# A change to a kernel

A Trainium2 kernel in raw Bass. Each change is traced through the code before it is run; then its result is given, and at the end why.

## The inputs

From the reference program:

~~~python
D_MODEL = 1024
BATCH = 1
SEQ = 256
DEPTH = 1
CTX_LEN = 256
GRID_W = 64
GLA_HEADS = 4
GLA_DK = 128
GLA_DV = 256
GLA_RANK = 16
GLA_TAU = 16.0
GLA_CHUNK = 64
GLA_QK = GLA_HEADS * GLA_DK
GLA_V = GLA_HEADS * GLA_DV
RET_HEADS = 4
RET_DK = 128
RET_DV = 256
RET_CHUNK = 128
RET_QK = RET_HEADS * RET_DK
RET_V = RET_HEADS * RET_DV
ROPE_BASE = 10000.0
N_GROUPS = 4
EXPERTS_PER_GROUP = 8
N_EXPERTS = N_GROUPS * EXPERTS_PER_GROUP
TOP_K = 2
EXPERT_FF = 256
MOE_BLOCK = 128
NORM_EPS = 1e-6
IN_SPLITS = (GLA_QK, GLA_QK, GLA_V, GLA_V, GLA_RANK, GLA_RANK,
             RET_QK, RET_QK, RET_V, RET_V, D_MODEL, D_MODEL)
IN_WIDTH = sum(IN_SPLITS)
HEAD_DIM = 64
ROPE_THETA = 10000.0
EPS = 1e-6
ATTN_SCALE = HEAD_DIM ** -0.5
Q_BLOCK = 128
DSA_HEADS = 8
DSA_Q_RANK = 256
DSA_KV_RANK = 128
IDX_HEADS = 8
IDX_DIM = 64
IDX_SCALE = IDX_HEADS ** -0.5 * IDX_DIM ** -0.5
DSA_TOPK_MAX = 256
NSA_HEADS = 8
NSA_KV_HEADS = 2
NSA_GROUP = NSA_HEADS // NSA_KV_HEADS
CMP_BLOCK = 32
def setup_inputs(seed=0):
    out = dict(first_inputs(seed))
    for name, value in second_inputs(seed + 1).items():
        if name != "x":
            out[name + "_2"] = value
    return out
def setup_inputs(seed=0):
    import zlib
    import numpy as np
    out = dict(_drawn_inputs(seed))
    spreads = {}
    factors = {'b_router_group': 8.0,
     'b_router_expert': 2.759,
     'norm1_g_2': 2.772,
     'dsa_cq_g_2': 3.261,
     'dsa_ckv_g_2': 8.0,
     'idx_k_ln_g_2': 3.867,
     'idx_k_ln_b_2': 4.706,
     'dsa_qn_g_2': 8.0,
     'dsa_kn_g_2': 8.0,
     'nsa_cmp_pe_2': 8.0,
     'nsa_qn_g_2': 8.0,
     'nsa_kn_g_2': 8.0,
     'norm2_g_2': 8.0,
     'mem_norm_g_2': 8.0,
     'xq_norm_g_2': 8.0,
     'xk_norm_g_2': 8.0,
     'norm3_g_2': 9.602}
    for name, (base, spread) in spreads.items():
        noise = np.random.default_rng([zlib.crc32(name.encode()), seed]).standard_normal(out[name].shape)
        drawn = base * np.exp(spread * noise) if base else spread * noise
        out[name] = __import__('jax').numpy.asarray(drawn.astype(out[name].dtype))
    for name, factor in factors.items():
        out[name] = (out[name] * factor).astype(out[name].dtype)
    return out
~~~

## The kernel

This version passes the check below. Parts that the changes do not touch are left out, as marked.

~~~python
import numpy as np
import concourse.bass as bass
from concourse import mybir
from contextlib import ExitStack
F32 = mybir.dt.float32
U32 = mybir.dt.uint32
ALU = mybir.AluOpType
ACT = mybir.ActivationFunctionType
AX = mybir.AxisListType
P = 128
L = 256
NT = L // P
D = 1024
KD = D // P
HEADS, DK, DV = 4, 128, 256
RANK = 16
TAU = 16.0
EPS = 1e-6
# ... lines 19 to 21 left out
CAP = 64
# ... lines 23 to 32 left out
XH, XD = 4, 128
FF2 = 4096
TW = 2048
TC = TW // KD
RING = 6
NB = 4
# ... lines 39 to 96 left out
class Count:
    def __init__(self):
        self.n = 0
    def one(self):
# ... lines 101 to 107 stand in the diff
def offsets(table):
    at, where = 0, {}
# ... lines 110 to 115 left out
def plan():
    sums, freed = [], []
    def tile(*names):
        sums.extend(names)
        freed.append(("sum", len(sums)))
# ... lines 121 to 163 left out
    sums.extend(f"h2{k}" for k in range(4))
    sums.extend(["rt", "rank"])
# ... lines 166 to 172 stand in the diff
    tile("qd0", "qd1", "qi0", "qi1")
    sums.append("kvd")
    tile("ck0", "ck1")
    tile("cv0", "cv1")
    sums.extend(f"hT{n}" for n in TURNS)
    sums.append("kcT")
    sums.extend(f"cp{n}" for n in range(4))
    sums.extend(["co0", "co1"])
# ... lines 181 to 199 stand in the diff
    rowat, nrow = offsets(ROWS)
    st = ExitStack()
    with st:
        def sb(name, shape):
            return st.enter_context(nc.sbuf_tensor(name, shape, F32))
        def sem(name):
            return st.enter_context(nc.semaphore(name))
        ring = sb("ring", [P, RING, TW])
        consts = sb("consts", [P, nconst])
# ... lines 209 to 218 left out
        ss = sb("ss", [P, 4])
        ms = sb("ms", [P, 4])
        rt = sb("rt", [P, 4])
        rs = sb("rs", [P, 4])
# ... lines 223 to 228 left out
        memkv = sb("memkv", [P, 2048])
        over_i = st.enter_context(nc.sbuf_tensor("over_i", [P, 1], mybir.dt.int32))
        pool_mark = sb("pool_mark", [P, 1])
        warm = sb("warm", [P, 16])
        hms = sb("hms", [P, 64])
        hrt = sb("hrt", [P, 64])
# ... lines 235 to 240 stand in the diff
        def col(name, k):
            return cols[:, colat[name][0] + k:colat[name][0] + k + 1]
        def cols_of(name):
            return cols[:, colat[name][0]:colat[name][0] + colat[name][1]]
# ... lines 245 to 254 left out
        ident, ones = C("ident"), C("ones")
        hl = hTl[:, :].rearrange("p (k t) -> p k t", k=KD)
        hc = hTc[:, :].rearrange("p (k t) -> p k t", k=KD)
        QK, V, ST, FA, LC, LL, CX, SC, GT = 0, 4096, 8192, 12288, 14336, 16384, 18432, 24576, 25600
        xr = region(FA, 4, D)
        junk = region(ST, D)
# ... lines 261 to 278 left out
        g1bc, g2bc = region(V, D), region(V + 1024, D)
        ada2 = region(LL, 4 * TC)
        tmp = [region(V + 3072, 512), region(V + 3584, 512)]
        yT = region(ST, KD, L)
        hlat = region(ST + 2048, NT, D)
        xn2 = region(QK, NT, D)
# ... lines 285 to 288 left out
        sil_hid = region(LC + 512, 512)
        hT_PT = region(LC + 1024, 384)
        xgs = [region(ST, KD, 4 * CAP), region(FA, KD, 4 * CAP)]
        ysb = region(LC + 2560, D)
# ... lines 293 to 309 left out
        h1T = region(FA, KD, L)
        PC = 1792
        p2 = region(LC, NT, PC)
        R = region(17920, NT, 36, HD)
# ... lines 314 to 328 left out
        tm = [region(8576, 512), region(9088, 512)]
# ... lines 330 to 341 left out
        xn3 = region(4608, NT, D)
        hT3 = region(FA, KD, L)
        qx, qxT = region(22528, NT, 512), region(23552, XH, L)
# ... lines 345 to 350 left out
        bank = [st.enter_context(nc.psum_tensor(f"bank{k}", [P, 512], F32)) for k in range(8)]
        X, Y = bank[4], bank[5]
        O = [bank[6], bank[7]]
        acc = bank[4:8]
# ... lines 355 to 358 left out
        sum_ready, sum_taken = sem("sum_ready"), sem("sum_taken")
        ada_ready, rows_ready, adaT_ready, mod_ready = sem("ada_ready"), sem("rows_ready"), sem("adaT_ready"), sem("mod_ready")
        sc_ready = sem("sc_ready")
        squares, means, roots, normed = sem("squares"), sem("means"), sem("roots"), sem("normed")
# ... lines 363 to 370 left out
        class Round:
            def __init__(self, tag):
                self.g_done, self.u_done = sem(tag + "gates_done"), sem(tag + "ups_done")
                self.xg_ready, self.xg_taken = sem(tag + "gathered"), sem(tag + "gathered_taken")
                self.t_ready, self.t_taken = sem(tag + "turned"), sem(tag + "turned_taken")
                self.y_ready, self.y_taken = sem(tag + "downs_done"), sem(tag + "downs_taken")
                self.p_ready, self.pw_ready = sem(tag + "places"), sem(tag + "weighted")
                self.sil_ready, self.hid_ready = sem(tag + "silus"), sem(tag + "hidden")
                self.added = sem(tag + "added")
        main, more = Round("moe_"), Round("more_")
        main.ahead, more.ahead = 0, 2
        moved = sem("moved")
# ... lines 383 to 389 stand in the diff
        idx_q_ready, pool_step = sem("idx_q_ready"), sem("pool_step")
        kc_ready, gates_ready = sem("kc_ready"), sem("gates_ready")
        idx_ready, idx_relu, idx_taken = sem("idx_ready"), sem("idx_relu"), sem("idx_taken")
# ... lines 393 to 399 stand in the diff
        act_step, dve_step = sem("act_step"), sem("dve_step")
        block = st.enter_context(nc.Block())
        @block.sync
        def _(sp):
            def load(t):
                if t >= RING:
                    kind, n = FREED[t - RING]
                    sp.wait_ge({"sum": sum_ready, "ada": ada_ready, "g": main.g_done, "u": main.u_done,
                                "y": main.y_ready, "ffo": ffo_done}[kind], n)
                at = t if t < MOE_AT + MOE_RING else t + MOE_RING
                sp.dma_start(ring[:, t % RING, :], stream[at]).then_inc(tile_loaded[t % RING], 16)
            def load_spare(s):
                sp.dma_start(spare[s], stream[MOE_AT + s]).then_inc(spare_loaded[s], 16)
            sp.dma_start(memx, mem.rearrange("b (i p) d -> p (b i) d", p=P)).then_inc(mem_in, 16)
# ... lines 414 to 433 left out
            with sp.Fori(1, QUADS) as q:
                for h in range(2):
                    for s in range(RING):
# ... lines 437 to 441 left out
                        dst, landed = ((spare[s], spare_loaded[s]), (ring[:, p, :], tile_loaded[p]))[h]
# ... lines 443 to 445 left out
            with sp.If(over > 0):
                sp.wait_ge(main.y_ready, 2 * PAIRS)
                with sp.Fori(0, L // CAP - 1) as r:
                    with sp.Fori(0, QUADS) as q:
                        for h in range(2):
                            for s in range(RING):
# ... lines 452 to 456 left out
                                dst, landed = ((spare[s], more_spare[s]), (ring[:, p, :], more_loaded[p]))[h]
# ... lines 458 to 461 left out
            for i in range(NT):
                sp.wait_ge(x_final, 2 * i + 2)
                sp.dma_start(out[0, P * i:P * i + P, :], hlat[:, i, :]).then_inc(out_done, 16)
            sp.wait_ge(out_done, 16 * NT)
        @block.gpsimd
        def _(pool):
            pool.dma_start(rows[:, :], rowdram.partition_broadcast(P)).then_inc(rows_in, 16)
            pool.memset(ada_rows, 0.0).then_inc(rows_zero, 1)
            pool.wait_ge(sum_ready, NO["fac3"] + 1)
            pool.memset(ada2, 0.0).then_inc(rows_zero, 1)
            pool.wait_ge(values, 8)
            pool.dma_start(hlat, x.rearrange("b (i p) d -> p (b i) d", p=P)).then_inc(reload_in, 16)
# ... lines 474 to 479 stand in the diff
                src, dst = R[:, i, 16:24, :], R2[:, i, 16:24, :]
                cb = C("cos2")[:, 32 * i:32 * i + 32].unsqueeze(1).broadcast_to([P, H2, 32])
                sb_ = C("sin2")[:, 32 * i:32 * i + 32].unsqueeze(1).broadcast_to([P, H2, 32])
                x1, x2 = src[:, :, 0:32], src[:, :, 32:64]
                for half, (u, v, op) in enumerate(((x1, x2, ALU.subtract), (x2, x1, ALU.add))):
# ... lines 485 to 488 left out
                    pool.tensor_tensor(dst[:, :, 32 * half:32 * half + 32], pt1, pt2, op).then_inc(pool_step, 1)
# ... lines 490 to 492 left out
        def _(act):
# ... lines 494 to 502 left out
            taken = Count()
            def take(name):
                assert NO[name] == taken.n, (name, SUMS[taken.n])
                act.wait_ge(sum_ready, NO[name] + 1)
                return bank[NO[name] % NB]
            def copy(name, dst, func=ACT.Copy, scale=1.0, two=256):
                b = take(name)
                act.activation(dst, b[:, :].rearrange("p (a b) -> p a b", b=two), func, scale=scale).then_inc(sum_taken, 1)
                taken.one()
            def turn_scaled(name, dst, k, gain):
                b = take(name)
                for n in range(2):
                    act.activation(dst[:, 2 * k + n, :], b[:, 256 * n:256 * n + 256], ACT.Copy,
                                   scale=col(gain, 2 * k + n)).then_inc((act_step, sum_taken)[n], 1)
                step.one()
                taken.one()
# ... lines 519 to 523 left out
            def preload(func):
                n = loads.one() - 1
                act.activation(warm[:, n:n + 1], ones[:, 0:1], func)
            def row_squares(src, n, junk=junk):
                for i in range(n):
                    act.activation(junk, src[:, i, :], ACT.Square, accum_out=ss[:, i:i + 1]).then_inc(squares, 1)
                    act.wait_ge(squares, sq.one())
# ... lines 531 to 742 left out
            def experts(R, r):
                def gathered(q, fill, n):
                    act.wait_ge(R.xg_ready, n)
                    b = bank[1 + fill % 2]
                    for m in range(2):
                        k = 2 * fill + m
                        ins = act.activation(xgs[q][:, k, :].rearrange("p (e j c) -> p j e c", e=4, j=NT),
# ... lines 750 to 756 left out
                with act.Fori(0, QUADS // 2) as i:
                    for n in range(4):
# ... lines 759 to 761 left out
                        act.activation(sil, bank[0][:, 0:FF], ACT.Silu).then_inc(R.sil_ready, 1)
                        gathered(1 - q, 2 * h, r * fills + (i * 8 + (2 * n + 5)))
                        act.wait_ge(R.t_ready, r * PAIRS + (i * 4 + (n + 1)))
                        act.activation(hT_PT, bank[3][:, 0:384], ACT.Copy).then_inc(R.t_taken, 1)
                        gathered(1 - q, 2 * h + 1, r * fills + (i * 8 + (2 * n + 6)))
            preload(ACT.Silu)
            experts(main, 0)
            act.wait_ge(over_ready, 1)
            over = act.value_load(over_i[0:1, 0:1], min_val=0, max_val=1)
# ... lines 771 to 792 stand in the diff
                if j == 5:
                    act.wait_ge(head_ms, 3)
                    act.activation(hrt[:, 0:16], hms[:, 0:16], ACT.Sqrt).then_inc(head_rt, 1)
            act.wait_ge(sum_taken, taken.n)
            act.activation(gates, p2[:, :, 1736:1760].rearrange("p i (h c) -> p i h c", c=3), ACT.Sigmoid).then_inc(gates_ready, 1)
            copy("kb", kbT)
            b = take("cT0")
            for n in range(2):
                act.activation(cT[:, n, :], b[:, 256 * n:256 * n + 256], ACT.Copy,
                               scale=col("cq_g", n)).then_inc((act_step, sum_taken)[n], 1)
# ... lines 803 to 805 left out
            act.activation(cT[:, 2, :], b[:, 0:256], ACT.Copy, scale=col("ckv_g", 0)).then_inc(sum_taken, 1)
# ... lines 807 to 855 left out
            for n in range(3 * H2 + 3):
                if n < 3 * H2:
# ... lines 858 to 862 left out
                    for i, (a, z) in enumerate(((0, 128), (128, 384))):
                        act.activation(sS[n % 3][:, a:z], sS[n % 3][:, a:z], ACT.Exp,
                                       bias=smx[:, 2 * (n % 4) + i:2 * (n % 4) + i + 1],
                                       accum_out=sm[:, i, hh:hh + 1]).then_inc((act_step, probs)[i], 1)
                    step.one()
                m = n - 2
                if 0 <= m < 3 * H2:
# ... lines 870 to 872 left out
                    act.activation(pT[m % 3], bank[6 + m % 2][:, 0:384], ACT.Copy).then_inc(pt_taken, 1)
                if m >= 4 and m % 4 == 1 or m == 3 * H2:
                    g = (m - 4) // 4 if m < 3 * H2 else 5
                    act.wait_ge(av_done, 4 * g + 4)
                    if g == 0:
                        act.wait_ge(o_taken, 0 + 1)
                    elif g >= 2:
                        act.wait_ge(o_taken, g)
# ... lines 881 to 901 stand in the diff
                copy(f"xqT{k}", qxT[:, 2 * k:2 * k + 2, :], scale=col("xq_g", 0))
            preload(ACT.Exp)
            for n in range(XH + 1):
                if n < XH:
                    act.wait_ge(s_max, 3 * H2 + n + 1)
                    for i in range(NT):
                        act.activation(xP[n % 2][:, 256 * i:256 * i + 256], bank[4 + n % 2][:, 256 * i:256 * i + 256], ACT.Exp,
                                       scale=XD ** -0.5, bias=smx[:, 2 * n + i:2 * n + i + 1],
                                       accum_out=ssum[:, 4 * i + n:4 * i + n + 1]).then_inc((act_step, probs)[i], 1)
                    step.one()
                m = n - 1
                if m >= 0:
# ... lines 914 to 916 left out
                    act.activation(xPT[m % 2], bank[6 + m % 2][:, :], ACT.Copy).then_inc(pt_taken, 1)
            for k in range(2):
                act.wait_ge(av_done, 3 * H2 + 2 * k + 2)
# ... lines 920 to 937 stand in the diff
        @block.tensor
        def _(pe):
            t = Count()
            done = Count()
            def tile():
                n = t.n
                pe.wait_ge(tile_loaded[n % RING], 16 * (n // RING + 1))
                t.one()
                return ring[:, n % RING, :].rearrange("p (k n) -> p k n", k=KD)
            def fresh(name):
                n = done.n
                assert NO[name] == n, (name, SUMS[n])
                if n >= NB:
                    pe.wait_ge(sum_taken, n - NB + 1)
                done.one()
                return bank[n % NB]
            def feature_rows(name, w, h):
# ... lines 955 to 959 left out
                mm.then_inc(sum_ready, 1)
            def token_rows(name, w, h):
                b = fresh(name)
                for i in range(NT):
                    for k in range(KD):
                        mm = pe.matmul(b[:, 256 * i:256 * i + 256], h[:, k, 128 * i:128 * i + 128], w[:, k, :],
                                       start=(k == 0), stop=(k == KD - 1))
                mm.then_inc(sum_ready, 1)
            def turn(name, src, k):
                b = fresh(name)
                for n in range(2):
                    for j in range(NT):
# ... lines 972 to 977 stand in the diff
                w = [tile() for _ in range(4)]
                for k in range(KD):
                    for g in range(4):
                        mm = pe.matmul(out_bank[32 * g:32 * g + m, at:at + TC], scv[:, k, 0:m], w[g][:, k, :],
                                       start=(k == 0), stop=(k == KD - 1), skip_group_check=True)
                return mm
            pe.wait_ge(normed, 2)
# ... lines 985 to 1177 left out
            def experts(R, r, ring_sem, spare_sem, base):
# ... lines 1179 to 1199 left out
                with pe.Fori(0, QUADS // 2) as i:
                    for n in range(4):
# ... lines 1202 to 1232 left out
                        for m in range(2):
                            pe.wait_ge(R.xg_taken, r * fills + (i * 8 + (2 * n + 5 + m)))
                            for k in range(2):
                                for j in range(NT):
                                    for e in range(2):
                                        to, of = CT * (2 * j + e), 128 * k + CT * (2 * e + j)
                                        mm = pe.matmul(bank[1 + m][to:to + CT, :], hT_PT[:, of:of + CT],
                                                       wd[e][:, k, 512 * m:512 * m + 512], start=(k == 0), stop=(k == 1),
                                                       skip_group_check=True)
                            mm.then_inc(R.y_ready, 1)
                pe.wait_ge(R.y_taken, r * (2 * PAIRS + 2) + (2 * PAIRS + 2))
# ... lines 1244 to 1250 stand in the diff
            with pe.If(over > 0):
                for s_ in (more.g_done, more.u_done, more.y_ready, more.y_ready) * 2:
                    pe.matmul(bank[3][0:1, 0:2], ident[:, 0:1], ident[:, 0:2], start=True, stop=True).then_inc(s_, 1)
# ... lines 1254 to 1264 stand in the diff
            for kv in range(2):
                for j in range(NT):
                    mm = pe.transpose(b[:, 256 * kv + 128 * j:256 * kv + 128 * j + 128],
                                      p2[:, j, KV0 + 128 * kv:KV0 + 128 * kv + 128], ident)
            mm.then_inc(sum_ready, 1)
            pe.wait_ge(cT_ready, 1)
            for name, tiles in (("cT0", (0, 1)), ("cT1", (2,))):
# ... lines 1272 to 1276 left out
                mm.then_inc(sum_ready, 1)
# ... lines 1278 to 1361 left out
            for n in range(3 * H2 + 3):
# ... lines 1363 to 1378 left out
                if m >= 0:
                    g, hh = divmod(m, 4)
                    b = bank[g % 2]
                    if hh == 0 and g >= 2:
                        pe.wait_ge(o_read, g - 1)
                    v = head(m)[3]
                    pe.wait_ge(pt_taken, m + 1)
                    T = pT[m % 3]
# ... lines 1387 to 1390 left out
            pe.wait_ge(o_taken, 7)
            for k in range(4):
                turn(f"aT{k}", OA, k)
# ... lines 1394 to 1405 stand in the diff
            pe.wait_ge(sum_taken, NO["xqT1"] + 1)
# ... lines 1407 to 1438 left out
            for j in range(2):
                tile()
                w = ring[:, (t.n - 1) % RING, :].rearrange("p (k n) -> p k n", k=4)
                for i in range(NT):
                    b = fresh(f"xp{j}{i}")
# ... lines 1444 to 1454 stand in the diff
                w = ring[:, (t.n - 1) % RING, :].rearrange("p (k n) -> p k n", k=2)
                pe.wait_ge(ff_ready, q + 1)
                for j in range(NT):
                    for n in range(2):
                        for k in range(2):
                            mm = pe.matmul(acc[2 * j + n][:, :], ffh[:, 2 * q + k, 128 * j:128 * j + 128],
# ... lines 1461 to 1466 left out
        def _(dve):
            step = Count()
            def W(ins):
                ins.then_inc(dve_step, 1)
                dve.wait_ge(dve_step, step.one())
            def root_means(n, when, many):
                dve.wait_ge(squares, when)
                dve.tensor_scalar(ms[:, 0:many], ss[:, 0:many], 1.0 / D, EPS, ALU.mult, ALU.add).then_inc(means, 1)
                dve.wait_ge(roots, n)
                dve.reciprocal(rs[:, 0:many], rt[:, 0:many]).then_inc(dve_step, 1)
                dve.wait_ge(dve_step, step.one())
# ... lines 1478 to 1503 left out
                dve.wait_ge(dve_step, step.one())
# ... lines 1505 to 1510 stand in the diff
                nxt = {"wait": NO[name] + 1}
                dve.wait_ge(sum_taken, nxt["wait"])
                dve.wait_ge(act_step, 4 + 8 + 3 * n + 3)
# ... lines 1514 to 1527 left out
            def gla_factors(h):
                dve.wait_ge(sum_taken, NO[f"fac{h}"] + 1)
                F = fac[h % 2].rearrange("p (d s) -> p d s", d=2)
                q2 = gq[:, h, :].unsqueeze(1).broadcast_to([P, 2, L])
# ... lines 1532 to 1657 left out
            def S(ins):
                return ins.then_inc(dve_step, 1)
# ... lines 1660 to 1723 left out
            def experts(R, r, first):
# ... lines 1725 to 1728 left out
                def places(e, n):
                    for j in range(NT):
                        ins = dve.tensor_tensor(of_tile(j), per_expert(pos, j, e), slots, ALU.is_equal)
# ... lines 1732 to 1744 left out
                with dve.Fori(0, QUADS // 2) as i:
                    for n in range(4):
                        q, h = divmod(n, 2)
                        if h == 0:
                            for j in range(NT):
                                ins = dve.tensor_tensor(
# ... lines 1751 to 1753 left out
                            ins.then_inc(R.pw_ready, 1)
# ... lines 1755 to 1757 left out
                        dve.wait_ge(R.u_done, r * PAIRS + (i * 4 + (n + 1 + R.ahead)))
                        dve.wait_ge(R.sil_ready, r * PAIRS + (i * 4 + (n + 1)))
# ... lines 1760 to 1766 stand in the diff
                dve.wait_ge(main.added, 1)
                dve.memset(sil, 0.0).then_inc(more.added, 1)
                with dve.Fori(0, L // CAP - 1) as r:
# ... lines 1770 to 1796 stand in the diff
            step.one()
            for i in range(NT):
                S(dve.bn_stats(stats[:, 6 * i:6 * i + 6], p2[:, i, 384:448]))
# ... lines 1800 to 1974 left out
            def finish(g):
                dve.wait_ge(o_read, g + 1)
                T = tm[g % 2].rearrange("p (i h e) -> p i h e", i=NT, h=4)
# ... lines 1978 to 2022 left out
                    finish(n // 4 - 2)
# ... lines 2024 to 2037 stand in the diff
            W(dve.tensor_reduce(hms[:, 0:8], qsq, AX.X, ALU.add))
            dve.tensor_scalar(hms[:, 0:8], hms[:, 0:8], 1.0 / XD, EPS, ALU.mult, ALU.add).then_inc(head_ms, 1)
            dve.wait_ge(head_rt, 7)
            W(dve.reciprocal(hms[:, 0:8], hrt[:, 0:8]))
# ... lines 2042 to 2049 left out
            W(dve.reciprocal(ssum[:, 0:8], ssum[:, 0:8]))
            rx = ssum[:, 0:8].rearrange("p (i h) -> p h i", i=NT)
            for k in range(2):
                dve.wait_ge(o_read, 6 + k + 1)
                dve.tensor_tensor(ox[:, :, 256 * k:256 * k + 256].rearrange("p i (h e) -> p h i e", h=2),
# ... lines 2055 to 2068 stand in the diff
                dve.tensor_tensor(f, f, f, ALU.mult).then_inc(ff_ready, 1)
            for n in range(4):
# ... lines 2071 to 2077 stand in the diff
    return t.reshape(P, TW)
def row_tile(w, at):
# ... lines 2080 to 2121 left out
def layouts(a):
    def cl(v):
        return np.asarray(v).reshape(-1, P).T
    ba = a["b_ada"][0]
# ... lines 2126 to 2131 stand in the diff
    rows = np.concatenate([a["b_router_group"][0], a["b_router_expert"][0], a["dsa_qn_g_2"][0], a["nsa_qn_g_2"][0],
                           a["dsa_kn_g_2"][0], a["nsa_kn_g_2"][0, 1], a["nsa_kn_g_2"][0, 2], a["idx_k_ln_g_2"][0],
                           a["idx_k_ln_b_2"][0], a["nsa_kn_g_2"][0, 0]])
    bias = np.concatenate([ba[2048:3072], ba[5120:6144], a["norm_final"]])
    cvec = np.stack([cl(a["c"][0]), cl(a["c_ctx"])], 2).reshape(P, KD * 2)
# ... lines 2137 to 2157 left out
~~~

## The check

Each version is built for the chip and then run in the instruction-level simulator with its race detector on. The run must end, and the outputs must be finite and agree with the reference within bounds. A version can fail by a data race, a semaphore race, a deadlock, NaN or inf, wrong values, a read of memory that it has not written, or a refusal by the build. The simulator fills memory that was never written with NaN and refuses most reads of bytes that still belong to an earlier tile.

## Change 1, to the kernel above

~~~diff
--- before.py
+++ after.py
@@ -101,7 +101,7 @@
         self.n += 1
         return self.n
 COLS = [("b_sh1", 8), ("b_sc1", 8), ("norm_mix", 8), ("b_sh2", 8), ("b_sc2", 8), ("norm_ffn", 8),
-        ("gla_norm", 2), ("norm1", 8), ("norm2", 8), ("mem_norm", 8), ("norm3", 8), ("cq_g", 2),
+        ("gla_norm", 2), ("norm1", 8), ("norm2", 8), ("mem_norm", 8), ("norm3", 8), ("nfin", 8), ("cq_g", 2),
         ("ckv_g", 1), ("xq_g", 1), ("xk_g", 1), ("pe", 64)]
 ROWS = [("router_b", 36), ("dsa_qn", 64), ("nsa_qn", 64), ("dsa_kn", 64), ("kn_slc", 64),
         ("kn_win", 64), ("idx_g", 64), ("idx_b", 64), ("kn_cmp", 64)]
@@ -166,7 +166,6 @@
     moe_at, moe_sums = len(freed), len(sums)
     for i in range(1, PAIRS, 2):
         freed.extend([("g", i + 1)] * 2 + [("u", i + 1)] * 2 + [("y", 2 * i + 2)] * 2)
-    sums.extend(f"p{k}" for k in range(4))
     for j in range(7):
         tile(f"pj{j}")
     sums.extend(["kb", "cT0", "cT1"])
@@ -181,19 +180,18 @@
     sums.extend(f"aT{k}" for k in range(4))
     for j in range(4):
         tile(f"ao{j}")
-    sums.extend(f"q2{k}" for k in range(4))
     for j in range(2):
         tile(f"xq{j}")
     sums.extend(["xqT0", "xqT1", "oxT0", "oxT1"])
     for j in range(2):
         tile(f"xp{j}0", f"xp{j}1")
-    sums.extend(f"q3{k}" for k in range(4))
     for j in range(16):
         tile(f"ff{j}")
     freed.extend(("ffo", j + 1) for j in range(16))
     return sums, freed, moe_at, moe_sums
 SUMS, FREED, MOE_AT, MOE_SUMS = plan()
 NO = {name: n for n, name in enumerate(SUMS)}
+RAW = {"pj": (0, 0), "xq": (4, 2), "ff": (8, 6)}
 def program(nc, stream, cdram, coldram, rowdram, biasdram, x, ctxt, cvec, wlr_d, wr_d, mem, wukv_d, out):
     where, nconst = const_layout()
     colat, ncol = offsets(COLS)
@@ -235,6 +233,9 @@
         smx = sb("smx", [P, 4 * 2])
         ssum = sb("ssum", [P, 2 * 8])
         top8 = sb("top8", [P, 16])
+        fcol = sb("fcol", [P, 8])
+        sp = sb("sp", [P, NT, 4])
+        rA, r1, r2s, r3 = sb("rA", [P, 2]), sb("r1", [P, 2]), sb("r2s", [P, 2]), sb("r3", [P, 4])
         def C(name):
             at, n = where[name]
             return consts[:, at:at + n]
@@ -383,7 +384,9 @@
         spare_loaded = [sem(f"spare_loaded{k}") for k in range(RING)]
         more_loaded = [sem(f"more_loaded{k}") for k in range(RING)]
         more_spare = [sem(f"more_spare{k}") for k in range(RING)]
-        moe_done, x2_ready = sem("moe_done"), sem("x2_ready")
+        raw_ready, raw_act, raw_dve = sem("raw_ready"), sem("raw_act"), sem("raw_dve")
+        u_act, u_dve, t_ready, x2_ready = sem("u_act"), sem("u_dve"), sem("t_ready"), sem("x2_ready")
+        rA_ready, r1_ready, r2_ready, fcol_ready = sem("rA_ready"), sem("r1_ready"), sem("r2_ready"), sem("fcol_ready")
         mem_in = sem("mem_in")
         head_ms, head_rt = sem("head_ms"), sem("head_rt")
         heads_ready, cT_ready, bl_ready = sem("heads_ready"), sem("cT_ready"), sem("bl_ready")
@@ -393,7 +396,7 @@
         cs_ready, cs_sub, cs_exp = sem("cs_ready"), sem("cs_sub"), sem("cs_exp")
         s_ready, s_max, probs, pt_ready, pt_taken, av_done = (
             sem("s_ready"), sem("s_max"), sem("probs"), sem("pt_ready"), sem("pt_taken"), sem("av_done"))
-        o_read, o_taken, x1_done = sem("o_read"), sem("o_taken"), sem("x1_done")
+        o_read, o_taken = sem("o_read"), sem("o_taken")
         kx_ready, qx_ready, ox_ready = sem("kx_ready"), sem("qx_ready"), sem("ox_ready")
         tile0_done = sem("tile0_done")
         ff_ready, ffo_done, x_final = sem("ff_ready"), sem("ffo_done"), sem("x_final")
@@ -474,6 +477,10 @@
             pool.dma_start(region(V, 2048), biasdram[0:2048].partition_broadcast(P)).then_inc(bias_in, 16)
             pool.wait_ge(res_done, 4)
             pool.dma_start(g1bc, biasdram[2048:3072].partition_broadcast(P)).then_inc(nfin_in, 16)
+            pool.wait_ge(rA_ready, 1)
+            for i in range(NT):
+                pool.wait_ge(squares, 12 + i + 1)
+                pool.tensor_scalar(hlat[:, i, :], hlat[:, i, :], rA[:, i:i + 1], None, ALU.mult).then_inc(x2_ready, 1)
             pool.wait_ge(sum_taken, NO["qi1"] + 1)
             turns = Count()
             for i in range(NT):
@@ -771,22 +778,44 @@
             with act.If(over > 0):
                 with act.Fori(0, L // CAP - 1) as r:
                     experts(more, r)
-            def squares_as_ready(ready, first, per_tile):
+                act.wait_ge(more.added, L // CAP)
+            preload(ACT.Sqrt)
+            def raw_turned(phase, k, gain):
+                act.wait_ge(raw_ready, RAW[phase][0] + k + 1)
+                act.activation(hT3[:, 2 * k, :], bank[4 + 2 * (k % 2)][:, 0:256], ACT.Copy,
+                               scale=col(gain, 2 * k)).then_inc(raw_act, 1)
+            def piece_squares(src, junk, accum):
+                act.activation(junk, src, ACT.Square, accum_out=accum).then_inc(squares, 1)
+                act.wait_ge(squares, sq.one())
+            def copy_scaled(name, dst, r):
+                b = take(name)
                 for i in range(NT):
-                    act.wait_ge(ready, first + per_tile * (i + 1))
-                    act.activation(junk, hlat[:, i, :], ACT.Square, accum_out=ss[:, i:i + 1]).then_inc(squares, 1)
-                    act.wait_ge(squares, sq.one())
-            preload(ACT.Sqrt)
-            squares_as_ready(moe_done, 0, 2)
+                    act.activation(dst[:, i, :], b[:, 256 * i:256 * i + 256], ACT.Copy,
+                                   scale=r[:, i:i + 1]).then_inc((act_step, sum_taken)[i], 1)
+                step.one()
+                taken.one()
+            act.wait_ge(main.added, 1)
+            for n in range(2):
+                act.activation(hlat[:, 1, 512 * n:512 * n + 512], acc[2 + n][:, :], ACT.Copy).then_inc(u_act, 1)
+            act.wait_ge(fcol_ready, 1)
+            for k in (0, 2):
+                act.wait_ge(raw_ready, k + 1)
+                for n in range(2):
+                    ins = act.activation(h1T[:, 2 * k + n, :], bank[(NO["pj0"] + k) % NB][:, 256 * n:256 * n + 256], ACT.Copy,
+                                         scale=fcol[:, 2 * k + n:2 * k + n + 1])
+                ins.then_inc(raw_act, 1)
+            for n in range(4):
+                piece_squares(acc[n][:, :], junk[:, 0:512], sp[:, n // 2, n % 2:n % 2 + 1])
             act.wait_ge(means, 4)
             act.activation(rt[:, 0:2], ms[:, 0:2], ACT.Sqrt).then_inc(roots, 1)
-            squares_as_ready(x2_ready, 0, 1)
+            for i in range(NT):
+                act.wait_ge(t_ready, i + 1)
+                piece_squares(hlat[:, i, :], junk, ss[:, i:i + 1])
             act.wait_ge(means, 5)
             act.activation(rt[:, 0:2], ms[:, 0:2], ACT.Sqrt).then_inc(roots, 1)
-            for k in range(4):
-                turn_scaled(f"p{k}", h1T, k, "norm1")
+            act.wait_ge(r1_ready, 1)
             for j in range(7):
-                copy(f"pj{j}", p2[:, :, TC * j:TC * j + TC])
+                copy_scaled(f"pj{j}", p2[:, :, TC * j:TC * j + TC], r1)
                 if j == 2:
                     act.wait_ge(head_ms, 2)
                     act.activation(hrt[:, 42:48], hms[:, 42:48], ACT.Sqrt).then_inc(head_rt, 1)
@@ -881,21 +910,27 @@
                     act.activation(tm[g % 2], bank[g % 2][:, :], ACT.Copy).then_inc(o_read, 1)
             for k in range(4):
                 copy(f"aT{k}", oT2[:, 2 * k:2 * k + 2, :])
+            preload(ACT.Sqrt)
+            act.wait_ge(o_taken, 7)
             for j in range(4):
-                if j < 2:
-                    act.wait_ge(o_taken, 6 + j)
-                else:
-                    act.wait_ge(x1_done, j - 1)
-                copy(f"ao{j}", tm[j % 2].rearrange("p (a b) -> p a b", a=2))
-            preload(ACT.Sqrt)
-            act.wait_ge(x1_done, 4)
-            row_squares(hlat, 2)
+                taken.one()
+            def chunk_squares(k):
+                act.wait_ge(sum_taken, NO[f"ao{k}"] + 1)
+                for i in range(NT):
+                    piece_squares(hlat[:, i, 256 * k:256 * k + 256], tm[1][:, 256 * i:256 * i + 256], sp[:, i, k:k + 1])
+            chunk_squares(0)
+            chunk_squares(1)
+            raw_turned("xq", 0, "norm2")
+            chunk_squares(2)
+            raw_turned("xq", 1, "norm2")
+            raw_turned("xq", 2, "norm2")
+            chunk_squares(3)
+            raw_turned("xq", 3, "norm2")
             act.wait_ge(means, 6)
             act.activation(rt[:, 0:2], ms[:, 0:2], ACT.Sqrt).then_inc(roots, 1)
-            for k in range(4):
-                turn_scaled(f"q2{k}", hT3, k, "norm2")
+            act.wait_ge(r2_ready, 1)
             for j in range(2):
-                copy(f"xq{j}", qx[:, :, TC * j:TC * j + TC])
+                copy_scaled(f"xq{j}", qx[:, :, TC * j:TC * j + TC], r2s)
             act.wait_ge(head_ms, 7)
             act.activation(hrt[:, 0:8], hms[:, 0:8], ACT.Sqrt).then_inc(head_rt, 1)
             for k in range(2):
@@ -920,18 +955,23 @@
                 act.activation(tm[k], bank[k][:, :], ACT.Copy).then_inc(o_read, 1)
             for k in range(2):
                 copy(f"oxT{k}", oxT[:, 2 * k:2 * k + 2, :])
+            preload(ACT.Sqrt)
             act.wait_ge(ox_ready, 2)
             for n in range(4):
-                if n >= 2:
-                    act.wait_ge(x1_done, 4 + n - 1)
-                copy(f"xp{n // 2}{n % 2}", tm[n % 2].rearrange("p (a b) -> p a b", a=2))
-            preload(ACT.Sqrt)
-            act.wait_ge(x1_done, 8)
-            row_squares(hlat, 2)
+                taken.one()
+            def half_squares(n):
+                act.wait_ge(sum_taken, NO[f"xp{n // 2}{n % 2}"] + 1)
+                piece_squares(hlat[:, n % 2, 512 * (n // 2):512 * (n // 2) + 512], tm[n % 2], sp[:, n % 2, n // 2:n // 2 + 1])
+            half_squares(0)
+            raw_turned("ff", 0, "norm3")
+            raw_turned("ff", 1, "norm3")
+            half_squares(1)
+            raw_turned("ff", 2, "norm3")
+            raw_turned("ff", 3, "norm3")
+            half_squares(2)
+            half_squares(3)
             act.wait_ge(means, 7)
             act.activation(rt[:, 0:2], ms[:, 0:2], ACT.Sqrt).then_inc(roots, 1)
-            for k in range(4):
-                turn_scaled(f"q3{k}", hT3, k, "norm3")
             for j in range(16):
                 copy(f"ff{j}", ffh[:, 2 * j:2 * j + 2, :], func=ACT.Relu)
             assert taken.n == len(SUMS)
@@ -972,6 +1012,27 @@
                         mm = pe.transpose(b[:, 256 * n + 128 * j:256 * n + 128 * j + 128],
                                           src[:, j, 256 * k + 128 * n:256 * k + 128 * n + 128], ident)
                 mm.then_inc(sum_ready, 1)
+            def turn_raw(k, lo, hi):
+                for n in range(2):
+                    for j in range(NT):
+                        mm = pe.transpose((lo, hi)[n][:, 128 * j:128 * j + 128],
+                                          hlat[:, j, 256 * k + 128 * n:256 * k + 128 * n + 128], ident)
+                mm.then_inc(raw_ready, 1)
+            def raw_turned(phase, k):
+                pe.wait_ge(raw_act, RAW[phase][1] + k + 1)
+                pe.wait_ge(raw_dve, RAW[phase][1] + k + 1)
+            def token_chunk(b, w, h, c):
+                for k in (2 * c, 2 * c + 1):
+                    for i in range(NT):
+                        mm = pe.matmul(b[:, 256 * i:256 * i + 256], h[:, k, 128 * i:128 * i + 128], w[:, k, :],
+                                       start=(k == 0 and i == 0), stop=(k == KD - 1), skip_group_check=True)
+                return mm
+            def feature_chunk(b, w, h, c):
+                for k in (2 * c, 2 * c + 1):
+                    for n in range(2):
+                        mm = pe.matmul(b[:, 256 * n:256 * n + 256], w[:, k, 128 * n:128 * n + 128], h[:, k, :],
+                                       start=(k == 0 and n == 0), stop=(k == KD - 1), skip_group_check=True)
+                return mm
             pe.wait_ge(tables_in, 16)
             scv = sc[:, :].rearrange("p (k c) -> p k c", c=2)
             def modulation(out_bank, at, m):
@@ -1244,7 +1305,8 @@
                 scatter().then_inc(R.added, 1)
             pe.wait_ge(acc_open, 1)
             for n in range(4):
-                pe.matmul(acc[n][:, :], hT_PT[:, 0:128], consts[:, 0:512], start=True, stop=False, skip_group_check=True)
+                pe.matmul(acc[n][:, :], ident, hlat[:, n // 2, 512 * (n % 2):512 * (n % 2) + 512],
+                          start=True, stop=False, skip_group_check=True)
             experts(main, 0, tile_loaded, spare_loaded, lambda s: 16 * ((MOE_AT + s) // RING + 1))
             pe.wait_ge(over_ready, 1)
             over = pe.value_load(over_i[0:1, 0:1], min_val=0, max_val=1)
@@ -1254,11 +1316,19 @@
                 with pe.Fori(0, L // CAP - 1) as r:
                     experts(more, r, more_loaded, more_spare, lambda s: 16)
             t.n += MOE_RING
-            pe.wait_ge(normed, 10)
             for k in range(4):
-                turn(f"p{k}", xn2, k)
-            pe.wait_ge(sum_taken, NO["p3"] + 1)
-            for j in range(7):
+                if k % 2 == 0:
+                    pe.wait_ge(u_dve, k // 2 + 1)
+                    pe.wait_ge(u_act, k // 2 + 1)
+                b = bank[(NO["pj0"] + k) % NB]
+                turn_raw(k, b[:, 0:256], b[:, 256:512])
+            w = tile()
+            b = fresh("pj0")
+            for c in range(4):
+                pe.wait_ge((raw_act, raw_dve)[c % 2], c // 2 + 1)
+                mm = token_chunk(b, w, h1T, c)
+            mm.then_inc(sum_ready, 1)
+            for j in range(1, 7):
                 token_rows(f"pj{j}", tile(), h1T)
             pe.wait_ge(sum_taken, NO["pj6"] + 1)
             b = fresh("kb")
@@ -1394,12 +1464,21 @@
             pe.wait_ge(sum_taken, NO["aT3"] + 1)
             for j in range(4):
                 token_rows(f"ao{j}", tile(), oT2)
-            pe.wait_ge(normed, 12)
-            for k in range(4):
-                turn(f"q2{k}", xn3, k)
-            pe.wait_ge(sum_taken, NO["q23"] + 1)
-            for j in range(2):
-                token_rows(f"xq{j}", tile(), hT3)
+                if j >= 1:
+                    pe.wait_ge(sum_taken, NO[f"ao{j - 1}"] + 1)
+                    if j == 3:
+                        raw_turned("xq", 0)
+                    turn_raw(j - 1, bank[4 + 2 * ((j - 1) % 2)], bank[5 + 2 * ((j - 1) % 2)])
+            w = tile()
+            b = fresh("xq0")
+            for c in range(4):
+                if c == 2:
+                    pe.wait_ge(sum_taken, NO["ao3"] + 1)
+                    turn_raw(3, bank[6], bank[7])
+                raw_turned("xq", c)
+                mm = token_chunk(b, w, hT3, c)
+            mm.then_inc(sum_ready, 1)
+            token_rows("xq1", tile(), hT3)
             pe.wait_ge(qx_ready, 1)
             for k in range(2):
                 turn(f"xqT{k}", qx, k)
@@ -1444,11 +1523,21 @@
                     for k in range(4):
                         mm = pe.matmul(b[:, :], oxT[:, k, 128 * i:128 * i + 128], w[:, k, :], start=(k == 0), stop=(k == 3))
                     mm.then_inc(sum_ready, 1)
-            pe.wait_ge(normed, 14)
-            for k in range(4):
-                turn(f"q3{k}", xn3, k)
-            pe.wait_ge(sum_taken, NO["q33"] + 1)
-            for j in range(16):
+                    if (j, i) == (1, 0):
+                        pe.wait_ge(sum_taken, NO["xp01"] + 1)
+                        for k in range(2):
+                            turn_raw(k, bank[4 + 2 * k], bank[5 + 2 * k])
+            w = tile()
+            b = fresh("ff0")
+            for c in range(4):
+                if c == 2:
+                    pe.wait_ge(sum_taken, NO["xp11"] + 1)
+                    for k in range(2):
+                        turn_raw(2 + k, bank[4 + 2 * k], bank[5 + 2 * k])
+                raw_turned("ff", c)
+                mm = feature_chunk(b, w, hT3, c)
+            mm.then_inc(sum_ready, 1)
+            for j in range(1, 16):
                 feature_rows(f"ff{j}", tile(), hT3)
             for q in range(16):
                 tile()
@@ -1505,6 +1594,7 @@
             dve.scalar_tensor_tensor(m1[:, 8:16, :], m1[:, 8:16, :], 1.0,
                                      cols_of("norm_mix").unsqueeze(2).broadcast_to([P, 8, 2]),
                                      ALU.add, ALU.mult).then_inc(mod_ready, 1)
+            dve.tensor_tensor(fcol[:, :], cols_of("norm1"), cols_of("nfin"), ALU.mult).then_inc(fcol_ready, 1)
             for n in range(8):
                 i, d = divmod(n, 2)
                 name = f"z{i}{d}"
@@ -1760,7 +1850,8 @@
                         dve.tensor_tensor(hid, sil, bank[0][:, FF:2 * FF], ALU.mult).then_inc(R.hid_ready, 1)
                         for m in range(2):
                             dve.wait_ge(R.y_ready, r * (2 * PAIRS) + (i * 8 + (2 * n + m + 1 + 2 * R.ahead)))
-                            dve.tensor_copy(ysb[:, 512 * m:512 * m + 512], bank[1 + m][:, :]).then_inc(R.y_taken, 1)
+                            dve.tensor_tensor(ysb[:, 512 * m:512 * m + 512], bank[1 + m][:, :],
+                                              g2bc[:, 512 * m:512 * m + 512], ALU.mult).then_inc(R.y_taken, 1)
             experts(main, 0, True)
             over = dve.value_load(over_i[0:1, 0:1], min_val=0, max_val=1)
             with dve.If(over > 0):
@@ -1770,27 +1861,35 @@
                     experts(more, r, False)
                 dve.wait_ge(more.added, L // CAP)
             dve.wait_ge(main.added, 1)
-            gated = [tmp[0], tmp[1], sil_hid, tmp[0]]
-            for n in range(5):
-                if n < 4:
-                    if n == 3:
-                        dve.wait_ge(moe_done, 1)
-                    S(dve.tensor_tensor(gated[n], acc[n][:, :], g2bc[:, 512 * (n % 2):512 * (n % 2) + 512], ALU.mult))
-                    step.one()
-                m = n - 1
-                if m >= 0:
-                    dve.wait_ge(dve_step, step.n - (1 if n < 4 else 0))
-                    hs = hlat[:, m // 2, 512 * (m % 2):512 * (m % 2) + 512]
-                    dve.tensor_tensor(hs, hs, gated[m], ALU.add).then_inc(moe_done, 1)
-            dve.wait_ge(moe_done, 4)
-            root_means(4, 10, 2)
+            for n in range(2):
+                dve.tensor_copy(hlat[:, 0, 512 * n:512 * n + 512], acc[n][:, :]).then_inc(u_dve, 1)
+            def raw_turned(phase, k, gain):
+                dve.wait_ge(raw_ready, RAW[phase][0] + k + 1)
+                dve.tensor_scalar(hT3[:, 2 * k + 1, :], bank[5 + 2 * (k % 2)][:, 0:256], col(gain, 2 * k + 1), None,
+                                  ALU.mult).then_inc(raw_dve, 1)
+            for k in (1, 3):
+                dve.wait_ge(raw_ready, k + 1)
+                for n in range(2):
+                    ins = dve.tensor_scalar(h1T[:, 2 * k + n, :], bank[(NO["pj0"] + k) % NB][:, 256 * n:256 * n + 256],
+                                            fcol[:, 2 * k + n:2 * k + n + 1], None, ALU.mult)
+                ins.then_inc(raw_dve, 1)
+            dve.wait_ge(raw_ready, 4)
             dve.wait_ge(nfin_in, 16)
             for i in range(NT):
-                dve.scalar_tensor_tensor(hlat[:, i, :], hlat[:, i, :], rs[:, i:i + 1], g1bc, ALU.mult, ALU.mult).then_inc(x2_ready, 1)
-            dve.wait_ge(x2_ready, 2)
-            root_means(5, 12, 2)
-            for i in range(NT):
-                dve.tensor_scalar(xn2[:, i, :], hlat[:, i, :], rs[:, i:i + 1], None, ALU.mult).then_inc(normed, 1)
+                dve.tensor_tensor(hlat[:, i, :], hlat[:, i, :], g1bc, ALU.mult).then_inc(t_ready, 1)
+            dve.wait_ge(squares, 12)
+            W(dve.tensor_reduce(ss[:, 2:4], sp[:, :, 0:2], AX.X, ALU.add))
+            dve.tensor_scalar(ms[:, 0:2], ss[:, 2:4], 1.0 / D, EPS, ALU.mult, ALU.add).then_inc(means, 1)
+            dve.wait_ge(roots, 4)
+            dve.reciprocal(rA[:, :], rt[:, 0:2]).then_inc(rA_ready, 1)
+            dve.wait_ge(rA_ready, 1)
+            W(dve.tensor_tensor(ms[:, 2:4], rA[:, :], rA[:, :], ALU.mult))
+            dve.wait_ge(squares, 14)
+            W(dve.tensor_tensor(ms[:, 2:4], ms[:, 2:4], ss[:, 0:2], ALU.mult))
+            dve.tensor_scalar(ms[:, 0:2], ms[:, 2:4], 1.0 / D, EPS, ALU.mult, ALU.add).then_inc(means, 1)
+            dve.wait_ge(roots, 5)
+            W(dve.reciprocal(r1[:, :], rt[:, 0:2]))
+            dve.tensor_tensor(r1[:, :], r1[:, :], rA[:, :], ALU.mult).then_inc(r1_ready, 1)
             dve.wait_ge(sum_taken, NO["pj1"] + 1)
             m4 = hms[:, 44:48].rearrange("p (i c) -> p i c", c=2)
             S(dve.tensor_tensor(cq, p2[:, :, 0:384], p2[:, :, 0:384], ALU.mult))
@@ -2024,14 +2123,27 @@
             finish(4)
             dve.wait_ge(o_taken, 6)
             finish(5)
-            n = 0
+            dve.wait_ge(x2_ready, 2)
+            dve.wait_ge(sum_taken, NO["ao0"])
             for j in range(4):
-                dve.wait_ge(sum_taken, NO[f"ao{j}"] + 1)
+                dve.wait_ge(sum_ready, NO[f"ao{j}"] + 1)
                 hs = hlat[:, :, 256 * j:256 * j + 256]
-                dve.tensor_tensor(hs, hs, tm[j % 2].rearrange("p (a b) -> p a b", a=2), ALU.add).then_inc(x1_done, 1)
-            root_means(6, 14, 2)
-            for i in range(NT):
-                dve.tensor_scalar(xn3[:, i, :], hlat[:, i, :], rs[:, i:i + 1], None, ALU.mult).then_inc(normed, 1)
+                b = bank[NO[f"ao{j}"] % NB]
+                dve.tensor_tensor(hs, hs, b[:, :].rearrange("p (a b) -> p a b", a=2), ALU.add).then_inc(sum_taken, 1)
+                if j >= 1:
+                    raw_turned("xq", j - 1, "norm2")
+            raw_turned("xq", 3, "norm2")
+            def pieces_root(n, when, many, r, r_ready=None):
+                dve.wait_ge(squares, when)
+                W(dve.tensor_reduce(ss[:, 0:2], sp[:, :, 0:many], AX.X, ALU.add))
+                dve.tensor_scalar(ms[:, 0:2], ss[:, 0:2], 1.0 / D, EPS, ALU.mult, ALU.add).then_inc(means, 1)
+                dve.wait_ge(roots, n)
+                ins = dve.reciprocal(r, rt[:, 0:2])
+                if r_ready is None:
+                    W(ins)
+                else:
+                    ins.then_inc(r_ready, 1)
+            pieces_root(6, 22, 4, r2s[:, :], r2_ready)
             dve.wait_ge(sum_taken, NO["xq1"] + 1)
             q8 = qx.rearrange("p i (h e) -> p (i h) e", h=XH)
             W(dve.tensor_tensor(qsq, q8, q8, ALU.mult))
@@ -2055,14 +2167,19 @@
                                   tm[k].rearrange("p (h i e) -> p h i e", h=2, i=2),
                                   rx[:, 2 * k:2 * k + 2, :].unsqueeze(3).broadcast_to([P, 2, 2, XD]),
                                   ALU.mult).then_inc(ox_ready, 1)
+            dve.wait_ge(sum_taken, NO["xp00"])
             for n in range(4):
                 j, i = divmod(n, 2)
-                dve.wait_ge(sum_taken, NO[f"xp{j}{i}"] + 1)
+                dve.wait_ge(sum_ready, NO[f"xp{j}{i}"] + 1)
                 hs = hlat[:, i, 512 * j:512 * j + 512]
-                dve.tensor_tensor(hs, hs, tm[n % 2], ALU.add).then_inc(x1_done, 1)
-            root_means(7, 16, 2)
-            for i in range(NT):
-                dve.tensor_scalar(xn3[:, i, :], hlat[:, i, :], rs[:, i:i + 1], None, ALU.mult).then_inc(normed, 1)
+                dve.tensor_tensor(hs, hs, bank[NO[f"xp{j}{i}"] % NB][:, :], ALU.add).then_inc(sum_taken, 1)
+                if n == 2:
+                    for k in range(2):
+                        raw_turned("ff", k, "norm3")
+            for k in range(2, 4):
+                raw_turned("ff", k, "norm3")
+            pieces_root(7, 26, 2, r3[:, 0:2])
+            W(dve.tensor_tensor(r3[:, 2:4], r3[:, 0:2], r3[:, 0:2], ALU.mult))
             for j in range(16):
                 dve.wait_ge(sum_taken, NO[f"ff{j}"] + 1)
                 f = ffh[:, 2 * j:2 * j + 2, :]
@@ -2071,7 +2188,7 @@
                 if n % 2 == 0:
                     dve.wait_ge((tile0_done, ffo_done)[n // 2], (1, 16)[n // 2])
                 hs = hlat[:, n // 2, 512 * (n % 2):512 * (n % 2) + 512]
-                dve.tensor_tensor(hs, hs, acc[n][:, :], ALU.add).then_inc(x_final, 1)
+                dve.scalar_tensor_tensor(hs, acc[n][:, :], r3[:, 2 + n // 2:3 + n // 2], hs, ALU.mult, ALU.add).then_inc(x_final, 1)
 def column_tile(w, at, width=TC):
     t = np.zeros((P, KD, TC), w.dtype)
     t[:, :, :width] = w[:, at:at + width].reshape(KD, P, width).transpose(1, 0, 2)
@@ -2126,6 +2243,7 @@
     cols = np.concatenate([cl(ba[0:1024]), cl(ba[1024:2048]), cl(a["norm_mix"][0]), cl(ba[3072:4096]),
                            cl(ba[4096:5120]), cl(a["norm_ffn"][0]), cl(a["gla_norm"][0]), cl(a["norm1_g_2"][0]),
                            cl(a["norm2_g_2"][0]), cl(a["mem_norm_g_2"][0]), cl(a["norm3_g_2"][0]),
+                           cl(a["norm_final"]),
                            cl(a["dsa_cq_g_2"][0]), cl(a["dsa_ckv_g_2"][0]), cl(a["xq_norm_g_2"][0]),
                            cl(a["xk_norm_g_2"][0]),
                            np.concatenate([a["nsa_cmp_pe_2"][0].transpose(2, 0, 1).reshape(HD, 64)] * 2, 0)], 1)
~~~

### Trace

1. Hunks in order:
- COLS gains `nfin`, 8 wide.
- `plan` drops `p*`, `q2*` and `q3*`. `RAW` is added.
- New tiles: `fcol`, `sp`, `rA`, `r1`, `r2s`, `r3`.
- New semaphores; `moe_done` and `x1_done` go.
- Pool scales `hlat` by `rA`.
- Act: copies acc[2:4] to `hlat`, evacuates raw transposes, takes piecewise squares, uses `copy_scaled`, and leaves ao/xp to DVE.
- PE: `turn_raw`, chunked matmuls, and acc seeded with `hlat` through `ident`.
- DVE: `fcol`, `ysb` times `g2bc`, new norm chains, adds straight from PSUM, final scale by r3 squared.
- Host: `cols` gains `norm_final`.

2. Host order. COLS puts `nfin` after `norm3`, and the concatenation puts `cl(a["norm_final"])` after norm3_g_2. Both are 8 columns wide, so they agree.

3. Seed matmul. `ident` times `hlat[:, n//2, 512*(n%2)...]` into acc[n] gives a full 512-column bank with start=True. Is `hlat` final by then? PE has already run the `h2`, `rt` and `rank` sums, and the `h2` sums turn a normalised copy of `hlat`. The increment of `acc_open` is left out. The order rests on those earlier sums, and the old layout of acc (tile n//2, half n%2) matches.

4. `g2bc` is now read inside `experts` rather than after it. No printed wait stood between the end of `experts` and the old read, so its readiness comes from earlier or hidden lines. It lies at 5120..6144, clear of xgs (8192..10240, 12288..14336). The multiply has one PSUM input and one SBUF input, which is legal. Gating rows before the scatter is linear, so acc = x + gate*moe.

5. End of MoE. Act and DVE both wait for `main.added` 1. On overflow both wait for `more.added` 4: one memset plus three rounds. DVE copies acc[0], acc[1] to tile 0 (u_dve 1, 2), and Act copies acc[2], acc[3] to tile 1 (u_act 1, 2). PE at k=0 waits for 1 and 1 (columns 0..511), and at k=2 for 2 and 2. Can Act's squares of acc[0] collide with DVE's copy of it? Act first waits for raw_ready 3, which needs u_dve 2, so DVE has finished with those banks.

6. Raw transposes use banks (NO["pj0"]+k)%4. Earlier readers of banks 0..3 on Act and DVE precede their u increments. `fresh("pj0")` reuses the k=0 bank. Chunk c=0 waits for raw_act 1, c=1 for raw_dve 1, c=2 for raw_act 2 and c=3 for raw_dve 2. pj1..pj3 therefore find their banks read.

7. Chunked accumulation opens two column halves in one bank. Only (k=0, i=0) has start. The Trainium skill's PSUM page says the first matmul clears the bits of the whole bank for the written quadrants, and a later group on disjoint columns finds them clear and overwrites. M is 128 here, so all quadrants are covered, and k=1 onward accumulates. `feature_chunk` has the same shape.

8. Squares. Eight exist before. The acc pieces make 12, the `t_ready` rows 14, chunk squares 22 and half squares 26. The waits are 12, 14, 22 and 26, and pool waits for 13 and 14. Means and roots run 4, 5, 6, 7. `ms[:, 0:2]` is rewritten only after roots 4, when Act has read it. `ss[:, 2:4]` (DVE) and `ss[:, 0:2]` (Act) are disjoint.

9. Algebra: t = u*nfin; rA = 1/rms(u). r1 = rA/sqrt(rA²·Σt²/D+eps), and h1T carries u*norm1*nfin. Scaling the projection rows by r1 is exact. Pool makes hlat = t*rA.

10. Pool's write of `hlat[:, i]` follows rA_ready, which comes after DVE's t write, and squares 13+i, after Act's read. PE's reads ended at raw_ready 4, which DVE awaited before writing t. DVE's next use waits for x2_ready 2. Pool touches only SBUF.

11. `fcol` on DVE: its write increments only `fcol_ready`, which DVE never awaits. Many later DVE instructions are awaited through `dve_step` before the read, and the queue is strict FIFO. Act waits for `fcol_ready` 1. No stale read follows.

12. ao phase, `sum_taken` ownership. DVE waits for sum_taken NO["ao0"], so all Act increments are in, then makes four. Act resumes at xq0 only after `r2_ready`, which follows all four. The two increment streams cannot interleave.

13. ao deadlock run. DVE adds 0, then 1, then waits for raw_ready 5. PE issues that after ao1 and sum_taken ao0+1. DVE's j=2 add gives Act chunk 2. PE at j=3 waits for raw_act 3 and raw_dve 3; Act reaches that after chunks 0 and 1. turn 2 uses banks 4, 5. In xq0, c=1 waits for 4 and 4, which frees banks 6, 7, and c=2 then waits for ao3+1 and turns k=3. Every wait has a producer that does not depend on it.

14. `hT3` (12288..14336) is now written while PE still multiplies ao2 and ao3 from `oT2`, and later xp11 from `oxT`. Could they overlap? The regions of `oT2` and `oxT` are in omitted lines, so this cannot be closed or turned into a finding. The printed regions `tm` (8576..9600), `hlat` (10240..12288) and `qx`/`qxT` (from 22528) are clear of it.

15. `tm[1]` as scratch for squares: its last reader is `finish(5)`, and Act waits for o_taken 7. In the xp phase Act waits for ox_ready 2. `sp` is rewritten only after means 4 and means 6, past DVE's reduces.

16. xp phase. turn_raw 0, 1 follow sum_taken xp01+1, so columns 0..511 of both tiles are added. Turns 2, 3 follow xp11+1, and banks 4..7 are free because c=0 and c=1 waited for raw 7 and 8. DVE's n=2 add precedes its raw waits, and PE does not need the n=2 add for them. xp11 waits only on older sums. No cycle.

17. Final scale. The hidden layer is relu(h)² without the norm, so r3² on the output is exact: relu(r·h)² = r²·relu(h)² for r>0. r3[:, 2:3] and r3[:, 3:4] serve tiles 0 and 1. `scalar_tensor_tensor` computes acc*scalar + hs, with one PSUM tensor.

18. Counts and names. Act calls `taken.one()` four times for ao and four for xp, so the assertions hold. raw_act and raw_dve reach 2, 6 and 10, matching RAW offsets 0, 2 and 6. The shadowed `sp` in the sync block is a parameter there, harmless. SBUF growth is about 200 bytes per partition.

19. Weighing: no fault appears in the printed lines. The riskiest new access is the early write of `hT3` beside `oT2`, left open by hidden regions. Next is the `hlat` seed read, ordered by the earlier `h2` sums. Among the printed accesses, Act's reuse of acc[0:2] is closed by `act.wait_ge(raw_ready, k + 1)` at k=2. The forecast is a pass.

Verdict before the run: it passes the check (chance of passing: 80 in 100).

### Result

The version passed the check. It also gave the right result on a Trainium2 chip.

## Why change 1 passed

A near version failed with a data race:

~~~text
PsumBankConflict: PSUM bank conflict (core 0): Activation READ(bank2) and the earlier DVE READ(bank2) both use PSUM bank 2, partitions 0-31, and nothing orders them: the earlier instruction is DVE instruction #323 and engine Activation is only synchronized with DVE instructions through #321.
[cut]
~~~

From that version to this one (the hunks that bear on the fault; 9 others are left out):

~~~diff
--- before.py
+++ after.py
@@ -781,7 +781,8 @@
                 act.wait_ge(more.added, L // CAP)
             preload(ACT.Sqrt)
-            def raw_turned(phase, k, b, dst, gain):
-                act.wait_ge(raw_ready, RAW[phase] + k + 1)
-                act.activation(dst[:, 2 * k, :], b[:, 0:256], ACT.Copy, scale=gain).then_inc(raw_act, 1)
+            def raw_turned(phase, k, gain):
+                act.wait_ge(raw_ready, RAW[phase][0] + k + 1)
+                act.activation(hT3[:, 2 * k, :], bank[4 + 2 * (k % 2)][:, 0:256], ACT.Copy,
+                               scale=col(gain, 2 * k)).then_inc(raw_act, 1)
             def piece_squares(src, junk, accum):
                 act.activation(junk, src, ACT.Square, accum_out=accum).then_inc(squares, 1)
@@ -798,6 +799,10 @@
                 act.activation(hlat[:, 1, 512 * n:512 * n + 512], acc[2 + n][:, :], ACT.Copy).then_inc(u_act, 1)
             act.wait_ge(fcol_ready, 1)
-            for k in range(4):
-                raw_turned("pj", k, bank[(NO["pj0"] + k) % NB], h1T, fcol[:, 2 * k:2 * k + 1])
+            for k in (0, 2):
+                act.wait_ge(raw_ready, k + 1)
+                for n in range(2):
+                    ins = act.activation(h1T[:, 2 * k + n, :], bank[(NO["pj0"] + k) % NB][:, 256 * n:256 * n + 256], ACT.Copy,
+                                         scale=fcol[:, 2 * k + n:2 * k + n + 1])
+                ins.then_inc(raw_act, 1)
             for n in range(4):
                 piece_squares(acc[n][:, :], junk[:, 0:512], sp[:, n // 2, n % 2:n % 2 + 1])
@@ -1008,13 +1013,13 @@
                                           src[:, j, 256 * k + 128 * n:256 * k + 128 * n + 128], ident)
                 mm.then_inc(sum_ready, 1)
-            def turn_raw(k, b):
+            def turn_raw(k, lo, hi):
                 for n in range(2):
                     for j in range(NT):
-                        mm = pe.transpose(b[:, 256 * n + 128 * j:256 * n + 128 * j + 128],
+                        mm = pe.transpose((lo, hi)[n][:, 128 * j:128 * j + 128],
                                           hlat[:, j, 256 * k + 128 * n:256 * k + 128 * n + 128], ident)
                 mm.then_inc(raw_ready, 1)
             def raw_turned(phase, k):
-                pe.wait_ge(raw_act, RAW[phase] + k + 1)
-                pe.wait_ge(raw_dve, RAW[phase] + k + 1)
+                pe.wait_ge(raw_act, RAW[phase][1] + k + 1)
+                pe.wait_ge(raw_dve, RAW[phase][1] + k + 1)
             def token_chunk(b, w, h, c):
                 for k in (2 * c, 2 * c + 1):
@@ -1316,10 +1321,10 @@
                     pe.wait_ge(u_dve, k // 2 + 1)
                     pe.wait_ge(u_act, k // 2 + 1)
-                turn_raw(k, bank[(NO["pj0"] + k) % NB])
+                b = bank[(NO["pj0"] + k) % NB]
+                turn_raw(k, b[:, 0:256], b[:, 256:512])
             w = tile()
-            raw_turned("pj", 0)
             b = fresh("pj0")
             for c in range(4):
-                raw_turned("pj", c)
+                pe.wait_ge((raw_act, raw_dve)[c % 2], c // 2 + 1)
                 mm = token_chunk(b, w, h1T, c)
             mm.then_inc(sum_ready, 1)
@@ -1857,9 +1864,15 @@
             for n in range(2):
                 dve.tensor_copy(hlat[:, 0, 512 * n:512 * n + 512], acc[n][:, :]).then_inc(u_dve, 1)
-            def raw_turned(phase, k, b, dst, gain):
-                dve.wait_ge(raw_ready, RAW[phase] + k + 1)
-                dve.tensor_scalar(dst[:, 2 * k + 1, :], b[:, 256:512], gain, None, ALU.mult).then_inc(raw_dve, 1)
-            for k in range(4):
-                raw_turned("pj", k, bank[(NO["pj0"] + k) % NB], h1T, fcol[:, 2 * k + 1:2 * k + 2])
+            def raw_turned(phase, k, gain):
+                dve.wait_ge(raw_ready, RAW[phase][0] + k + 1)
+                dve.tensor_scalar(hT3[:, 2 * k + 1, :], bank[5 + 2 * (k % 2)][:, 0:256], col(gain, 2 * k + 1), None,
+                                  ALU.mult).then_inc(raw_dve, 1)
+            for k in (1, 3):
+                dve.wait_ge(raw_ready, k + 1)
+                for n in range(2):
+                    ins = dve.tensor_scalar(h1T[:, 2 * k + n, :], bank[(NO["pj0"] + k) % NB][:, 256 * n:256 * n + 256],
+                                            fcol[:, 2 * k + n:2 * k + n + 1], None, ALU.mult)
+                ins.then_inc(raw_dve, 1)
+            dve.wait_ge(raw_ready, 4)
             dve.wait_ge(nfin_in, 16)
             for i in range(NT):
~~~

The easiest break was the evacuation of the raw transposes. One `raw_ready` increment releases Act and DVE together, with nothing ordering the two. In the near version both took halves of one bank: Act `b[:, 0:256]`, DVE `b[:, 256:512]`, for each of four k. The message reports this kind of pair: Activation READ and an earlier DVE READ on bank 2. Bank 2 lies in 0..3, the banks of `bank[(NO["pj0"] + k) % NB]`, and the pj loop is the only near caller of `raw_turned` on Act and DVE that is printed.

This version gives each engine its own bank. In pj, Act takes `for k in (0, 2)` and DVE `for k in (1, 3)`, whole banks, four distinct ones by `(NO["pj0"] + k) % NB`. For `hT3`, `turn_raw` writes `lo` and `hi` in two banks; Act reads `bank[4 + 2 * (k % 2)]` and DVE `bank[5 + 2 * (k % 2)]`.

The deciding rule is in the Trainium skill's PSUM page, and the message agrees: two engines in one bank and quadrant collide, even read against read and on disjoint columns. The near `raw_turned` helpers would split any bank passed to them in the same way, but the near xq and ff calls are not printed and the message shows only one pair, so nothing shown tells whether those phases failed.

The trace in hindsight. The forecast was right, but no step asked whether Act and DVE read one bank after a shared `raw_ready`, the risk the near version failed on. Step 6 comes closest, giving each chunk's wait on `raw_act` or `raw_dve` without drawing the bank split. Step 13 lists banks only for deadlock and reuse.

Step 4 is false: "No printed wait stood between the end of `experts` and the old read". `dve.wait_ge(main.added, 1)` stood there. Whether it covered the write of `g2bc` is not printed.

Steps 3, 4 and 14 rest on left-out lines: the `acc_open` increment, the readiness of `g2bc`, and the regions of `oT2` and `oxT`. The pass settles these for the simulator, and the chip gave the right result.

To carry over. When a change splits the evacuation of a PSUM tile between ScalarE and VectorE behind one semaphore, check that each engine reads its own bank; disjoint columns of one bank still collide, even for two reads.
